# A change to a kernel

A Trainium2 kernel in Tile. Each change is traced through the code before it is run; then its result is given, and at the end why.

## The inputs

From the reference program:

~~~python
D_MODEL = 1024
BATCH = 1
SEQ = 512
DEPTH = 2
N_HEADS = 8
N_KV_HEADS = 2
HEAD_DIM = 64
ATTN_WIDTH = N_HEADS * HEAD_DIM
KV_WIDTH = N_KV_HEADS * HEAD_DIM
WINDOW = 128
BLOCK = 128
ROPE_DIM = HEAD_DIM // 4
ROPE_THETA = 500000.0
CONV_WIDTH = D_MODEL - ATTN_WIDTH
CONV_K = 3
MIX_WIDTH = ATTN_WIDTH + CONV_WIDTH
IN_WIDTH = ATTN_WIDTH + 2 * KV_WIDTH + 3 * CONV_WIDTH
SPLITS = (ATTN_WIDTH, ATTN_WIDTH + KV_WIDTH, ATTN_WIDTH + 2 * KV_WIDTH,
          ATTN_WIDTH + 2 * KV_WIDTH + CONV_WIDTH, ATTN_WIDTH + 2 * KV_WIDTH + 2 * CONV_WIDTH)
N_EXPERT_GROUPS = 4
EXPERTS_PER_GROUP = 8
N_EXPERTS = N_EXPERT_GROUPS * EXPERTS_PER_GROUP
TOP_K = 2
D_EXPERT = 512
MOE_BLOCK = 256
EPS = 1e-6
NEG_INF = -1e30
kernel_name = "hymba_style_hybrid_encoder"
_drawn_inputs = setup_inputs
def setup_inputs(seed: int = 0) -> dict:
    key = jax.random.key(seed)
    ks = jax.random.split(key, 17)
    f32 = jnp.float32
    nrm = lambda k, shape, scale: jax.random.normal(k, shape, f32) * scale
    res_scale = (2.0 * DEPTH) ** -0.5
    return {
        "x": nrm(ks[0], (BATCH, SEQ, D_MODEL), 1.0),
        "norm_mix": 1.0 + nrm(ks[1], (DEPTH, D_MODEL), 0.02),
        "w_in": nrm(ks[2], (DEPTH, D_MODEL, IN_WIDTH), D_MODEL ** -0.5),
        "attn_sink": nrm(ks[3], (DEPTH, N_HEADS), 0.5),
        "conv_w": nrm(ks[4], (DEPTH, CONV_K, CONV_WIDTH), CONV_K ** -0.5),
        "norm_attn_out": 1.0 + nrm(ks[5], (DEPTH, ATTN_WIDTH), 0.02),
        "norm_conv_out": 1.0 + nrm(ks[6], (DEPTH, CONV_WIDTH), 0.02),
        "w_out": nrm(ks[7], (DEPTH, MIX_WIDTH, D_MODEL), MIX_WIDTH ** -0.5 * res_scale),
        "norm_ffn": 1.0 + nrm(ks[8], (DEPTH, D_MODEL), 0.02),
        "w_router_group": nrm(ks[9], (DEPTH, D_MODEL, N_EXPERT_GROUPS), D_MODEL ** -0.5),
        "b_router_group": nrm(ks[10], (DEPTH, N_EXPERT_GROUPS), 0.01),
        "w_router_expert": nrm(ks[11], (DEPTH, D_MODEL, N_EXPERTS), D_MODEL ** -0.5),
        "b_router_expert": nrm(ks[12], (DEPTH, N_EXPERTS), 0.01),
        "w_expert_gate": nrm(ks[13], (DEPTH, N_EXPERTS, D_MODEL, D_EXPERT), D_MODEL ** -0.5),
        "w_expert_up": nrm(ks[14], (DEPTH, N_EXPERTS, D_MODEL, D_EXPERT), D_MODEL ** -0.5),
        "w_expert_down": nrm(ks[15], (DEPTH, N_EXPERTS, D_EXPERT, D_MODEL), D_EXPERT ** -0.5 * res_scale),
        "norm_final": 1.0 + nrm(ks[16], (D_MODEL,), 0.02),
    }
def setup_inputs(seed=0):
    import zlib
    import numpy as np
    out = dict(_drawn_inputs(seed))
    spreads = {}
    factors = {'attn_sink': 8.0,
     'norm_attn_out': 3.4,
     'norm_conv_out': 3.776,
     'norm_ffn': 2.805,
     'b_router_group': 5.68,
     'b_router_expert': 5.755,
     'norm_final': 2.864}
    for name, (base, spread) in spreads.items():
        noise = np.random.default_rng([zlib.crc32(name.encode()), seed]).standard_normal(out[name].shape)
        drawn = base * np.exp(spread * noise) if base else spread * noise
        out[name] = __import__('jax').numpy.asarray(drawn.astype(out[name].dtype))
    for name, factor in factors.items():
        out[name] = (out[name] * factor).astype(out[name].dtype)
    return out
~~~

## The kernel

This version passes the check below. Parts that the changes do not touch are left out, as marked.

~~~python
from contextlib import ExitStack
import numpy as np
import concourse.bass as bass
import concourse.tile as tile
from concourse import mybir
from concourse._compat import with_exitstack
F32 = mybir.dt.float32
F32R = mybir.dt.float32r
BF16 = mybir.dt.bfloat16
I32 = mybir.dt.int32
AF = mybir.ActivationFunctionType
OP = mybir.AluOpType
AX = mybir.AxisListType
P = 128
D = 1024
S = 512
NT = S // P
ND = D // P
DEPTH = 2
H = 8
HD = 64
E = 32
G = 4
EG = 8
DE = 512
NEG = -1e30
EPS = 1e-6
ROPE = 16
HALF = 8
FAR = 65536.0
PAIRS = [r + HALF if r < HALF else r - HALF if r < ROPE else r for r in range(32)]
STATIC = 4
BLOCKS = [
# ... lines 34 to 48 left out
NBLK = len(BLOCKS)
RANK, BASE, SLOTS, OFF, FIRST = [], [], [], [], []
for _b, _blk in enumerate(BLOCKS):
# ... lines 52 to 59 left out
    assert _o == P
assert sorted(RANK) == list(range(E)) and min(SLOTS) == 32 and RANK[:STATIC] == list(range(STATIC))
GROUPS = [(0, 1), (2,), (3, 4), (5, 6), (7, 8), (9, 10), (11, 12), (13,)]
GROUP_OF = {b: j for j, g in enumerate(GROUPS) for b in g}
WHOLE = 3
SUMS = {3: [0], 4: [1, 2], 5: [3, 4]}
MAXB = 32
NROW = 3 + 2 * E
def tiles_of(off, n):
    out = []
    while n:
        w = 128 if n >= 128 else 64 if n >= 64 else 32
        out.append((off, w))
        off, n = off + w, n - w
    return out
# ... lines 75 to 80 left out
C_N = _n
M_N = 2 * S + 3 * P
def shape_constants():
    c = np.zeros((P, C_N), np.float32)
    def put(name, v):
        a, b = _cols[name]
        c[:len(v), a:b] = v
# ... lines 88 to 101 left out
        sel[3 + n * E:3 + n * E + E, 2:] = np.eye(E)
    put("sel", sel)
    put("first", np.eye(E)[:1].T * np.ones((1, E)))
    put("rev", ones * (G - np.arange(G))[None, :])
    a, _ = _cols["rank"]
    c[:E, a] = RANK
    c[:E, a + 1] = force
    c[:E, a + 2] = SLOTS
    m = np.zeros((P, M_N), np.float32)
    pos = np.arange(S, dtype=np.float32)
    inv = np.float32(500000.0) ** (-np.arange(0, ROPE, 2, dtype=np.float32) / np.float32(ROPE))
    ang = pos[:, None] * inv[None, :].astype(np.float32)
    cos, sin = np.cos(ang).astype(np.float32), np.sin(ang).astype(np.float32)
    m[:, :S] = 1.0
    for b in (0, HD):
        for d in range(HALF):
            for r, sign in ((b + d, -1.0), (b + d + HALF, 1.0)):
                m[r, :S] = cos[:, d]
                m[r, S:2 * S] = sign * sin[:, d]
    qi, kj = np.arange(P)[:, None], np.arange(3 * P)[None, :]
    m[:, 2 * S:2 * S + 3 * P] = np.where(np.abs(kj - P - qi) <= P, 0.0, NEG)
    return np.concatenate([c, m], axis=1)
OSPLIT = [(kh, n, kk) for kh in (1, 0) for n in range(2) for kk in range(2)]
STEP = "P P K P S s T0 e T1 t1 n P R t0 w P P V v P P"
LATE = 1
PIN_MOE = NBLK
PINNED = "TG"
HEAD = ("T00 T01 T02 T03 T10 H00 T11 H01 T12 w0 H02 T13 H03 P00 T20 T30 H10 T21 T31 H11 T22 T32 H12 T23 T33 H13 w1 "
        "P01 c0 c1 c2 c3 P10 P11")
HEAD1 = ("f0 f1 f2 w0 T00 T10 H00 T01 T11 H01 f3 T02 T12 H02 T03 T13 H03 w1 P00 T20 T30 H10 T21 T31 H11 P10 "
         "T22 T32 H12 T23 T33 H13 c0 c1 c2 c3 P01 P11")
TURNS = ["BBCCDFBB", "BBBBCCBB"]
AHEAD = [2, 3]
BANKS = [["DF", "AA", "CC", "DF"], ["DF", "AA", "BB", "CC"]]
R_ATT, R_CNV, R_W, R_F, R_L = 0, 4, 8, 20, 28
N4 = 42
N2 = 6
KEEP_MIX, KEEP_OUT, KEEP_ROUTE, KEEP_FIRST, KEEP_SECOND, KEEP_PARTS, KEEP_LATE, KEEP_MOE = 28, 27, 5, 6, 8, 18, 20, 15
class Engine:
    def __init__(self, tc, engine):
        self.tc, self.engine, self.pinned = tc, engine, False
    def __getattr__(self, name):
        fn = getattr(self.engine, name)
        return (lambda *args, **kw: self.tc.keep_in_program_order(fn(*args, **kw))) if self.pinned else fn
@with_exitstack
def trunk(ctx, tc, x_d, norm_mix, w_in, attn_sink, conv_w, norm_attn_out, norm_conv_out, w_out,
          norm_ffn, w_rg, b_rg, w_re, b_re, w_gate, w_up, w_down, norm_final, consts, out, overflow=True):
    nc = tc.nc
    V, A, T, GP = (Engine(tc, e) for e in (nc.vector, nc.scalar, nc.tensor, nc.gpsimd))
    ctx.enter_context(tc.manual_schedule(engines={mybir.EngineType.SP}))
    fix = ctx.enter_context(tc.tile_pool(name="fix", bufs=1))
    t4p = ctx.enter_context(tc.tile_pool(name="t4", bufs=N4))
    t2p = ctx.enter_context(tc.tile_pool(name="t2", bufs=N2))
    smp = ctx.enter_context(tc.tile_pool(name="sm", bufs=1))
    psp = ctx.enter_context(tc.tile_pool(name="ps", bufs=2, space=bass.MemoryType.PSUM))
    def t4(shape, dt=F32):
        return t4p.tile(list(shape), dt, name="t4", tag="t4")
    def t2(shape, dt=F32):
        return t2p.tile(list(shape), dt, name="t2", tag="t2")
    def ps(tag, shape=(P, 512)):
        return psp.tile(list(shape), F32, name=tag, tag=tag, bufs=1 if tag in "DF" else 2)
    def small(name, shape, dt=F32, bufs=1):
        return smp.tile(list(shape), dt, name=name, tag=name, bufs=bufs)
    def f(ap):
        return ap.bitcast(F32)
    todo = []
    live = {}
    mem = {"held": 0, "keep": KEEP_MIX, "routed": -1, "experts": False}
    expert_of = {}
    def rows(w, n):
        return w.rearrange("(k p) c -> p k c", p=P)
    def load(key, shape, src, gate=-1):
        todo.append((key, shape, src, gate))
    FT = [("k", 4), ("v", 5), (("q", 0), 0)]
# ... lines 176 to 180 left out
        for n, (_, c) in enumerate(FT):
# ... lines 182 to 202 left out
    def expert(l, o):
        if (l, o) not in expert_of:
            expert_of[l, o] = nc.values_load(
                perm[l][o:o + 1, 0:1], engines=[mybir.EngineType.SP], min_val=0, max_val=E - 1,
                skip_runtime_bounds_check_because="a permutation of the experts' numbers")
        return expert_of[l, o]
    perm = {}
    def room(key):
        return max(mem["keep"], KEEP_MIX) if key[0] in ("in", "rope", "mask", "out") and mem["experts"] else mem["keep"]
    def pump(most=10 ** 6):
        while most and todo and mem["held"] < N4 - room(todo[-1][0]) and todo[-1][3] <= mem["routed"]:
            key, shape, src, _ = todo.pop()
            if isinstance(src, tuple):
                w, l, o, k0, k1 = src
                if o < STATIC:
                    src = w[l, o][k0:k1]
                else:
                    src = w[l][bass.ds(expert(l, o), 1), k0:k1, :].rearrange("o p f -> (o p) f")
                if len(shape) == 3:
                    src = src.rearrange("(p i) c -> p i c", i=2)
            t = t4(shape)
            nc.sync.dma_start(t[:, S:S + 3 * P] if key[0] == "mask" else t, src)
            live[key] = t
            mem["held"] += 1
            most -= 1
    def keep(n):
        mem["keep"] = n
        pump()
    def done(key):
        del live[key]
        mem["held"] -= 1
        pump()
    x = fix.tile([P, NT, D], F32, name="x")
    cst = fix.tile([P, C_N], F32, name="cst")
    nmix = DEPTH * ND
    npar = nmix + DEPTH * R_L
    par = t2([npar, P])
    sink = fix.tile([P, DEPTH, H], F32, name="sink")
    rb = fix.tile([P, DEPTH, G + E], F32, name="rb")
    wr = fix.tile([P, DEPTH, ND, G + E], F32, name="wr")
    def load_x(t):
        nc.sync.dma_start(x[:, t], x_d[0, t * P:(t + 1) * P, :])
    load_x(0)
    nc.sync.dma_start(cst[:, :P], consts[:, :P])
    nc.sync.dma_start(par[:nmix, :], norm_mix.rearrange("l (r p) -> (l r) p", p=P))
    load_x(1)
    pump(1)
    for t in range(2, NT):
        load_x(t)
    pump(5)
    nc.sync.dma_start(cst[:, P:], consts[:, P:C_N])
    gf = fix.tile([P, DEPTH, ND], F32, name="gf")
    for l in range(DEPTH):
        nc.sync.dma_start(gf[:, l].rearrange("p (c i) -> p c i", i=2), norm_ffn[l].rearrange("(c p i) -> p c i", p=P, i=2))
        b = nmix + l * R_L
        for src, o, n in ((norm_attn_out, R_ATT, 4), (norm_conv_out, R_CNV, 4), (norm_ffn, R_F, ND)):
            nc.sync.dma_start(par[b + o:b + o + n, :], src[l].rearrange("(r p) -> r p", p=P))
        nc.sync.dma_start(par[b + R_W:b + R_W + 12, :], conv_w[l].rearrange("t (r p) -> (t r) p", p=P))
    nc.sync.dma_start(sink, attn_sink[None].broadcast_to([P, DEPTH, H]))
    pump(6)
    nc.sync.dma_start(rb[:, :, :G], b_rg[None].broadcast_to([P, DEPTH, G]))
    nc.sync.dma_start(rb[:, :, G:], b_re[None].broadcast_to([P, DEPTH, E]))
    for l in range(DEPTH):
        nc.sync.dma_start(wr[:, l, :, :G], w_rg[l].rearrange("(k p) e -> p k e", p=P))
        nc.sync.dma_start(wr[:, l, :, G:], w_re[l].rearrange("(k p) e -> p k e", p=P))
    pump()
    def C(name):
        a, b = _cols[name]
        return cst[:, a:b]
    ident, iota = C("id"), C("iota")
    gx = fix.tile([P, DEPTH, ND], F32, name="gx")
    onesf = fix.tile([P, 1], F32, name="onesf")
    V.memset(onesf, 1.0 / 512)
    mhalf = fix.tile([P, 4], F32, name="mhalf")
    V.memset(mhalf, -0.5)
    onesb = fix.tile([P, P], BF16, name="onesb")
    V.memset(onesb, 1.0)
    manyb = fix.tile([P, E], BF16, name="manyb")
    V.memset(manyb, float(E))
    trib = fix.tile([P, P], BF16, name="trib")
    prm = fix.tile([P, npar], F32, name="prm")
    tr = fix.tile([P, NT, 2], F32, name="tr")
    def pin(*engines):
        for e in (V, A, T, GP):
            e.pinned = e in engines
    def late_parameters():
        was = [e for e in (V, A, T, GP) if e.pinned]
        pin(V, T)
        V.tensor_copy(trib, C("tri"))
        V.tensor_copy(tr[:, :, 0], C("tok"))
        pp = ps("F", (P, P))
        T.transpose(pp[:, :npar], par, ident[:npar, :npar])
        V.tensor_copy(prm, pp[:, :npar])
        pin(*was)
    def mixer_norms():
        pp = ps("F", (P, P))
        T.transpose(pp[:, :nmix], par[:nmix], ident[:nmix, :nmix])
        V.tensor_copy(gx.rearrange("p l k -> p (l k)"), pp[:, :nmix])
    def router_weights():
        for l in range(DEPTH):
            was = [e for e in (V, A, T, GP) if e.pinned]
            pin(V, *was)
            V.tensor_tensor(wr[:, l], wr[:, l], prm[:, nmix + l * R_L + R_F:nmix + l * R_L + R_F + ND, None].to_broadcast([P, ND, G + E]),
                            op=OP.mult)
            pin(*was)
    def transpose4(dst, srcs):
        for n, s in enumerate(srcs):
            T.transpose(dst[:, n * P:(n + 1) * P], s, ident)
    def rstd_of(mean, o, engine=GP):
        engine.tensor_scalar(o, mean, EPS, None, op0=OP.add)
        GP.tensor_tensor(o, o, mhalf[:, :o.shape[1]], op=OP.pow)
        return o
    def row_rstd(t, o=None):
        ss = small("ss", [P, 1], bufs=4)
        junk = t2([P, D], BF16)
        A.activation(junk, x[:, t], AF.Square, scale=D ** -0.5, accum_out=ss)
        return rstd_of(ss, small("rstd", [P, 1], bufs=8) if o is None else o)
    def halves_rstd(p):
        ss = small("ssh", [P, 2], bufs=4)
        for n in range(2):
            A.activation(t2([P, 512], BF16), p[n], AF.Square, scale=D ** -0.5, accum_out=ss[:, n:n + 1])
        o = small("rstd", [P, 1], bufs=8)
        GP.tensor_scalar(o, ss[:, 0:1], ss[:, 1:2], EPS, op0=OP.add, op1=OP.add)
        GP.tensor_tensor(o, o, mhalf[:, 0:1], op=OP.pow)
        return o
    def split(src, scale, hi, lo, engine=V):
        if scale is None:
            A.activation(hi, src, AF.Copy)
            engine.tensor_sub(lo, src, f(hi))
        else:
            A.activation(hi, src, AF.Copy, scale=scale)
            V.scalar_tensor_tensor(lo, src, scale, f(hi), op0=OP.mult, op1=OP.subtract)
    def chunk(t, k):
        c = k // 2
        return x[:, t, c * 256:(c + 1) * 256].rearrange("p (q i) -> p i q", i=2)[:, k % 2]
    wsp = {}
    def wsplit(l, n):
        hi, lo = t4([P, ND, P], F32R), t4([P, ND, P], F32R)
        split(live["in", l, n], None, hi, lo, GP if n < 2 and n + l else V)
        wsp[n] = (hi, lo)
        done(("in", l, n))
    def mixer(l, before):
        b0 = nmix + l * R_L
        g_att, g_cnv = prm[:, b0 + R_ATT:b0 + R_ATT + 4], prm[:, b0 + R_CNV:b0 + R_CNV + 4]
        cw = prm[:, b0 + R_W:b0 + R_W + 12].rearrange("p (t c) -> p t c", t=3)
        hhi, hlo = ([t4([P, 2, S], F32R) for _ in range(ND // 2)] for _ in range(2))
        pin(V, A, T)
        def proj(n, p, k0, k1, s=slice(0, S)):
            hi, lo = wsp[n]
            for k in range(k0, k1):
                a, b = hhi[k // 2][:, k % 2, s], hlo[k // 2][:, k % 2, s]
                T.matmul(p[:, s], hi[:, k], a, start=k == 0, stop=False)
                T.matmul(p[:, s], hi[:, k], b, start=False, stop=False)
                T.matmul(p[:, s], lo[:, k], a, start=False, stop=k == ND - 1)
        pp, hp = {}, {}
        rsv = small("rsv", [P, 3, NT])
        tags = list(TURNS[l])
        def stage(what, a, b):
            if what == "f":
                p = before(a)
                if p:
                    A.activation(x[:, a, :512], p[0], AF.Copy)
                    V.tensor_copy(x[:, a, 512:], p[1])
            elif what == "T":
                key = a // 2, b
                if key not in hp:
                    hp[key] = ps(tags.pop(0), (P, 2, 2 * P))
                for i in range(2):
                    T.transpose(hp[key][:, i, a % 2 * P:(a % 2 + 1) * P], x[:, a, (2 * b + i) * P:(2 * b + i + 1) * P], ident)
            elif what == "H":
                p, s = hp.pop((a, b)), slice(a * 2 * P, (a + 1) * 2 * P)
                for i in range(2):
                    split(p[:, i], gx[:, l, 2 * b + i:2 * b + i + 1], hhi[b][:, i, s], hlo[b][:, i, s])
            elif what == "w":
                wsplit(l, a)
            elif what == "P":
                if a not in pp:
                    pp[a] = ps("A")
                proj(a, pp[a], 0, ND, slice(b * 256, b * 256 + 256))
            else:
                A.activation(t2([P, D], BF16), x[:, a], AF.Square, scale=D ** -0.5, accum_out=rsv[:, 0, a:a + 1])
                if a == NT - 1:
                    rstd_of(rsv[:, 0], rsv[:, 1])
                    GP.tensor_mul(rsv[:, 2], rsv[:, 1], rsv[:, 1])
        if l == 0:
            mixer_norms()
        for what in (HEAD, HEAD1)[l].split():
            stage(what[0], int(what[1]), int((what + "0")[2]))
        pin()
        rope, mask = live["rope", l], live["mask", l][:, S:S + 3 * P]
        sq_row = live["mask", l][:, :S]
        cos, sin = rope[:, 0], rope[:, 1]
        st, q = {}, {}
        k2, kl = (t4([P, 2, S], F32R) for _ in range(2))
        v2 = t4([P, NT, 2, 2, HD], F32R)
        yc = [t4([P, 2, S]) for _ in range(2)]
        ya = [t4([P, 2, S]) for _ in range(2)]
        SM, PT, Y = {}, {}, {}
        def half(n):
            return slice(n * HD, (n + 1) * HD)
        pend = []
        def flush():
            while pend:
                pend.pop(0)()
        def normed():
            w = ps("C")
            for t in range(NT):
                T.matmul(w[:, t * P:(t + 1) * P], rsv[:, 1, t:t + 1].to_broadcast([P, P]), ident, start=t == 0,
                         stop=t == NT - 1, skip_group_check=True)
            V.tensor_mul(cos, cos, w)
            V.tensor_mul(sin, sin, w)
            A.activation(sq_row, w, AF.Square)
        pend.append(normed)
        def roped(p, scale, use):
            a, b = t2([P, S]), t2([P, S])
            A.activation(a, p, AF.Copy, scale=scale)
            def rest():
                V.stream_shuffle(b, a, PAIRS)
                GP.tensor_mul(a, a, cos)
                V.tensor_mul(b, b, sin)
                V.tensor_add(a, a, b)
                use(a)
            pend.append(rest)
        def take_k(a):
            for g in range(2):
                r, o = half(g), half(1 - g)
                A.activation(k2[r, g], a[r], AF.Copy)
                V.tensor_sub(kl[r, g], a[r], f(k2[r, g]))
                GP.tensor_copy(k2[o, g], f(k2[r, g]))
                GP.tensor_copy(kl[o, g], f(kl[r, g]))
        def take_q(j, a):
            q[j] = t4([P, 2, S], F32R)
            for hf in range(2):
                r, o = half(hf), half(1 - hf)
                A.activation(q[j][r, hf], a[r], AF.Copy)
                V.tensor_sub(q[j][o, hf], a[r], f(q[j][r, hf]))
        def take_v(a):
            w = ps("A")
            transpose4(w, [a[:, t * P:(t + 1) * P] for t in range(NT)])
            w = w.rearrange("p (t g c) -> p t g c", t=NT, g=2)
            for t in range(NT):
                split(w[:, t], rsv[:, 1, t:t + 1], v2[:, t, :, 0], v2[:, t, :, 1])
        def take(what, p):
            if what == "k":
                roped(p, 1.0, take_k)
            elif what == "v":
                a = t2([P, S])
                A.activation(a, p, AF.Copy)
                pend.append(lambda: take_v(a))
            elif what[0] == "q":
                roped(p, HD ** -0.5, lambda a: take_q(what[1], a))
            elif what[0] == "u":
                st["u"] = t2([P, S])
                V.tensor_mul(st["u"], p, sq_row)
            elif what[0] == "c":
                cu = t4([P, S + 2])
                GP.memset(cu[:, 0:1], 0.0)
                GP.memset(cu[:, S + 1:S + 2], 0.0)
                c, v = what[1], st["u"]
                V.tensor_mul(cu[:, 1:S + 1], p, v)
                A.activation(v, cu[:, 1:S + 1], AF.Copy, scale=cw[:, 1, c:c + 1])
                V.scalar_tensor_tensor(v, cu[:, 0:S], cw[:, 0, c:c + 1], v, op0=OP.mult, op1=OP.add)
                V.scalar_tensor_tensor(v, cu[:, 2:S + 2], cw[:, 2, c:c + 1], v, op0=OP.mult, op1=OP.add)
            else:
                c = what[1]
                V.tensor_mul(yc[c // 2][:, c % 2], p, st["u"])
                sums("c", c, yc[c // 2][:, c % 2])
        ssp = ps("F", (P, 2, NT))
        sqs = t4([P, 2, S])
        def sums(kind, c, y):
            n = 0 if kind == "c" else 1
            if c == 0:
                A.activation(sqs[:, n], y, AF.Square)
                return
            sq = t2([P, S])
            A.activation(sq, y, AF.Square)
            GP.tensor_add(sqs[:, n], sqs[:, n], sq)
            if c < 3:
                return
            def rest():
                for t in range(NT):
                    T.matmul(ssp[:, n, t:t + 1], sqs[:, n, t * P:(t + 1) * P], onesf, start=n == 0 and t == 0,
                             stop=True, skip_group_check=True)
            pend.append(rest)
        def half_rstd(n):
            if n not in rr_of:
                flush()
                o = small("rr", [P, NT], bufs=2)
                if n:
                    rstd_of(ssp[:, n], o, V)
                else:
                    V.tensor_mul(o, ssp[:, n], rsv[:, 2])
                    rstd_of(o, o, V)
                    V.tensor_mul(o, o, rsv[:, 1])
                rr_of[n] = o
            return rr_of[n]
        def span(i):
            return max(i - 1, 0), min(i + 1, NT - 1)
        def scores(u):
            j, i = u
            k0, k1 = span(i)
            w = (k1 - k0 + 1) * P
            nb = small("nb", [P, 4, 2], bufs=3)
            sm = t4([P, 2, 3 * P])
            sp = []
            for hf in range(2):
                s = ps("C")
                g, qs, ks = j // 2, slice(i * P, (i + 1) * P), slice(k0 * P, (k1 + 1) * P)
                T.matmul(s[:, :w], q[j][:, hf, qs], k2[:, g, ks], start=True, stop=False)
                T.matmul(s[:, :w], q[j][:, hf, qs], kl[:, g, ks], start=False, stop=True)
                sp.append(s)
            SM[u] = (sm, nb, sp)
        def greatest(u):
            j, i = u
            k0, k1 = span(i)
            w, m0 = (k1 - k0 + 1) * P, (k0 - i + 1) * P
            sm, nb, sp = SM[u]
            for hf in range(2):
                h = 2 * j + hf
                V.tensor_tensor_reduce(sm[:, hf, :w], sp[hf][:, :w], mask[:, m0:m0 + w], 1.0,
                                       sink[:, l, h:h + 1], OP.add, OP.max, nb[:, 0, hf:hf + 1])
            V.tensor_scalar(nb[:, 1], nb[:, 0], -1.0, None, op0=OP.mult)
            V.tensor_add(nb[:, 3], sink[:, l, 2 * j:2 * j + 2], nb[:, 1])
        def exps(u):
            k0, k1 = span(u[1])
            w = (k1 - k0 + 1) * P
            sm, nb, _ = SM[u]
            for hf in range(2):
                A.activation(sm[:, hf, :w], sm[:, hf, :w], AF.Exp, bias=nb[:, 1, hf:hf + 1],
                             accum_out=nb[:, 2, hf:hf + 1])
            A.activation(nb[:, 3], nb[:, 3], AF.Exp)
        def normalise(u):
            k0, k1 = span(u[1])
            w = (k1 - k0 + 1) * P
            sm, nb, _ = SM[u]
            V.tensor_add(nb[:, 2], nb[:, 2], nb[:, 3])
            V.reciprocal(nb[:, 2], nb[:, 2])
            for hf in range(2):
                V.tensor_scalar(sm[:, hf, :w], sm[:, hf, :w], nb[:, 2, hf:hf + 1], None, op0=OP.mult)
        def turn(u, hf):
            k0, k1 = span(u[1])
            n = k1 - k0 + 1
            if hf == 0:
                PT[u] = t4([P, 2, 3 * P], F32R), t4([P, 2, 3 * P], F32R), {}
            w = PT[u][2][hf] = ps("B")
            transpose4(w, [SM[u][0][:, hf, b * P:(b + 1) * P] for b in range(n)])
        def turned(u, hf):
            k0, k1 = span(u[1])
            n = k1 - k0 + 1
            split(PT[u][2][hf][:, :n * P], None, *(m[:, hf, :n * P] for m in PT[u][:2]))
            if hf:
                del SM[u]
        def values(u):
            j, i = u
            k0, k1 = span(i)
            hi, lo, _ = PT.pop(u)
            y, g = ps("D", (P, 2, P)), j // 2
            Y[u] = y
            for b in range(k1 - k0 + 1):
                c = slice(b * P, (b + 1) * P)
                T.matmul(y, v2[:, k0 + b, g].rearrange("p a c -> p (a c)"), hi[:, :, c], start=b == 0, stop=False,
                         skip_group_check=True)
                T.matmul(y[:HD], v2[:, k0 + b, g, 0], lo[:, :, c], start=False, stop=b == k1 - k0, skip_group_check=True)
        def valued(u):
            j, i = u
            y, s = Y.pop(u), slice(i * P, (i + 1) * P)
            yl = small("yl", [P, P])
            for hf in range(2):
                A.activation(yl[half(hf)], y[HD:, hf], AF.Copy)
                V.tensor_add(ya[j // 2][half(hf), j % 2, s], y[:HD, hf], yl[half(hf)])
            if i == NT - 1:
                sums("a", j, ya[j // 2][:, j % 2])
                del q[j]
        units = {}
        for j in range(4):
            for i in range(NT):
                units[4 + 4 * j + i] = (j, i)
        def step(n, parts, ahead, before):
            a, b = units.get(n), units.get(n - 1)
            for what in STEP.split():
                m = what[0]
                if m == "P":
                    parts.pop(0)()
                elif m == "K":
                    before()
                elif m == "R" and n != 1:
                    flush()
                elif m == "w":
                    ahead()
                elif m in "Ssen" and a:
                    {"S": scores, "s": greatest, "e": exps, "n": normalise}[m](a)
                elif m in "Tt" and b:
                    {"T": turn, "t": turned}[m](b, int(what[1]))
                elif m in "Vv" and b:
                    {"V": values, "v": valued}[m](b)
        wo, rr_of, yhi, ylo = {}, {}, {}, {}
        def ysplit(kh, c):
            n = c // 2
            if c % 2 == 0:
                yhi[kh, n], ylo[kh, n] = (t4([P, 2, S], F32R) for _ in range(2))
            y, g = ((ya, g_att), (yc, g_cnv))[kh]
            split(y[n][:, c % 2], g[:, c:c + 1], yhi[kh, n][:, c % 2], ylo[kh, n][:, c % 2])
        def osplit(kh, n, kk):
            hi, lo = t4([P, 2, S], F32R), t4([P, 2, S], F32R)
            split(live["out", l, kh, n, kk], None, hi, lo, GP)
            wo[kh, n, kk] = (hi, lo)
            done(("out", l, kh, n, kk))
        nf = len(FT)
        PINS = [dict(T=T, V=V, A=A, G=GP)[c] for c in PINNED]
        pin(*PINS)
        def last():
            pass
        for n in range(nf):
            p = pp[n] if n in pp else ps("A")
            def ahead():
                if n + 2 < nf:
                    pin(*(PINS if n >= 2 else [V, A, T]))
                    wsplit(l, n + 2)
                    pin(*PINS)
                else:
                    osplit(*OSPLIT[n + 2 - nf])
                if l == 0 and n == 2:
                    late_parameters()
                if l == 0 and n == 10:
                    router_weights()
            def part(k):
                if n not in pp:
                    proj(n, p, k, k + 1)
                if n == nf - 1 and k > 4:
                    ysplit(1, k - 5)
            step(n, [lambda k=k: part(k) for k in range(ND)], ahead, last)
            def last(n=n, p=p):
                take(FT[n][0], p)
                del wsp[n]
# ... lines 637 to 640 left out
        def out_part(kh, n, t, rr):
            p = ps("A")
            s = slice(t * P, (t + 1) * P)
            def part(k0, k1):
                for k in range(k0, k1):
                    hi, lo = wo[kh, n, k // 2]
                    yh, yl = (m[kh, k // 2][:, k % 2, s] for m in (yhi, ylo))
                    T.matmul(p, yh, hi[:, k % 2], start=k == 0, stop=False)
                    T.matmul(p, yh, lo[:, k % 2], start=False, stop=False)
                    T.matmul(p, yl, hi[:, k % 2], start=False, stop=k == 3)
                if k1 == 4:
                    xs = x[:, t, n * 512:(n + 1) * 512]
                    V.scalar_tensor_tensor(xs, p, rr()[:, t:t + 1], xs, op0=OP.mult, op1=OP.add)
            return part
        def out_group(*a):
            out_part(*a)(0, 4)
# ... lines 657 to 666 left out
        def ra():
            return half_rstd(1)
# ... lines 669 to 672 left out
        for t in range(e):
# ... lines 674 to 684 left out
            rt.mean(t)
        pin(T, A, GP)
        part = out_part(0, 0, e, ra)
        part(0, 2)
# ... lines 689 to 691 left out
        part(2, 4)
        pin(T, A, GP, V)
        for kh in range(2):
            rt.logits(e - 1, kh)
# ... lines 696 to 713 left out
        rt.ranks(e)
        counts(rt.st)
        rt.gather(e - 1, 1)
        for kh in range(2):
            rt.gather(e, kh)
        return rt.st
    def router(l):
        L = small("L", [P, NT, G + E])
# ... lines 722 to 731 left out
        rk = ps("D", (P, NT, E))
        xp, xt, lg, pg = {}, {}, [], {}
        ss2 = small("ss2", [P, 2])
        class rt:
            def mean(t, n=None):
                if n is None:
                    row_rstd(t, tr[:, t, 1:2])
                    return
                junk = t2([P, 512], BF16)
                A.activation(junk, x[:, t, n * 512:(n + 1) * 512], AF.Square, scale=D ** -0.5, accum_out=ss2[:, n:n + 1])
                if n:
                    o = tr[:, t, 1:2]
                    GP.tensor_scalar(o, ss2[:, 0:1], ss2[:, 1:2], EPS, op0=OP.add, op1=OP.add)
                    GP.tensor_tensor(o, o, mhalf[:, 0:1], op=OP.pow)
            def turn(t, kh):
                p = ps("B")
                transpose4(p, [x[:, t, (kh * 4 + k) * P:(kh * 4 + k + 1) * P] for k in range(4)])
                xp[t, kh] = p
            def taken(t, kh, engine=A):
                xt[t, kh] = t2([P, 4, P])
                p = xp.pop((t, kh)).rearrange("p (k t) -> p k t", k=4)
                if engine is A:
                    A.activation(xt[t, kh], p, AF.Copy)
                else:
                    V.tensor_copy(xt[t, kh], p)
            def logits(t, kh):
                if not lg:
                    lg.append(ps("C", (P, NT, G + E)))
                w = xt.pop((t, kh))
                for k in range(4):
                    T.matmul(lg[0][:, t], w[:, k], wr[:, l, kh * 4 + k], start=t == 0 and kh == 0 and k == 0,
                             stop=kh == 1 and k == 3, skip_group_check=True)
            def choose(t):
                V.scalar_tensor_tensor(L[:, t], lg[0][:, t], tr[:, t, 1:2], rb[:, l], op0=OP.mult, op1=OP.add)
                w = small("w4", [P, 2, G], bufs=2)
                V.tensor_reduce(v[:, 0, t:t + 1], L[:, t, :G], axis=AX.X, op=OP.max)
                V.scalar_tensor_tensor(w[:, 0], L[:, t, :G], v[:, 0, t:t + 1], rev, op0=OP.is_ge, op1=OP.mult)
                V.tensor_reduce(v[:, 3, t:t + 1], w[:, 0], axis=AX.X, op=OP.max)
                V.tensor_scalar(w[:, 1], rev, v[:, 3, t:t + 1], 1.0, op0=OP.is_equal, op1=OP.subtract)
                V.scalar_tensor_tensor(me[:, t].rearrange("p (g e) -> p g e", g=G),
                                       w[:, 1, :, None].to_broadcast([P, G, EG]), -NEG,
                                       L[:, t, G:].rearrange("p (g e) -> p g e", g=G), op0=OP.mult, op1=OP.add)
                V.max(m8[:, t], me[:, t])
                V.max_index(i8[:, t], m8[:, t], me[:, t])
                V.tensor_scalar(oh1[:, t], io32, i8[:, t, 0:1], None, op0=OP.is_equal)
                V.scalar_tensor_tensor(ab[:, t], io32, i8[:, t, 1:2], oh1[:, t], op0=OP.is_equal, op1=OP.add)
            def ranks(t):
                V.tensor_scalar(far[:, t], ab[:, t, :n0], -FAR, FAR, op0=OP.mult, op1=OP.add)
                for u in range(t):
                    T.matmul(rk[:, t], onesb, ab[:, u], start=u == 0, stop=False)
                T.matmul(rk[:, t], trib, ab[:, t], start=t == 0, stop=True)
                for e in range(n0):
                    V.tensor_scalar(oh[:, t, OFF[e]:OFF[e] + SLOTS[e]], iota[:, :SLOTS[e]], rk[:, t, e:e + 1],
                                    far[:, t, e:e + 1], op0=OP.subtract, op1=OP.is_equal)
                V.tensor_scalar(oh2[:, t], io32, i8[:, t, 1:2], None, op0=OP.is_equal)
            def gather(t, kh):
                if t == 0:
                    pg[kh] = ps("FC"[kh], (P, 4, P))
                for k in range(4):
                    T.matmul(pg[kh][:, k], chunk(t, kh * 4 + k), oh[:, t], start=t == 0 and k == 0,
                             stop=t == NT - 1, skip_group_check=True)
            st = dict(ranks=ranks, gather=gather, pg=pg, L=L, v=v, oh1=oh1, oh2=oh2, wk=wk, me=me, ge=ge, rks=rks, gt=gt, ab=ab, m8=m8, oh=oh, rk=rk)
        return rt
    def counts(q):
        ab = q["ab"]
        a0 = _cols["rank"][0]
        p = ps("B", (P, 4 + E))
        kc, kr = p[:, :4], p[:, 4:]
        T.matmul(kc[:E, 0:1], ident[:E, :E], cst[:E, a0 + 1:a0 + 2], start=True, stop=False)
        for t in range(NT):
            T.matmul(kc[:E, 0:1], ab[:, t], manyb[:, 0:1], start=False, stop=t == NT - 1)
        T.matmul(kr[:E], C("first")[:E], C("force")[:E], start=True, stop=False)
        for t in range(NT):
            T.matmul(kr[:E], manyb, ab[:, t], start=False, stop=t == NT - 1)
        q.update(kc=kc, kr=kr)
    def order(l, q):
# ... lines 808 to 811 left out
        above = small("above", [E, E], BF16)
        V.tensor_scalar(above, kr[:E], sc[:, 0:1], None, op0=OP.is_lt)
        rp = ps("B", (P, E))
        T.matmul(rp, onesb[:E], above, start=True, stop=True)
        mt = small("mt", [E, E])
        V.tensor_scalar(mt, rp[:E], cst[:E, a0:a0 + 1], None, op0=OP.is_equal)
        pf = small("pf", [E, E])
        V.tensor_tensor(pf, mt, iota[:E, :E], op=OP.mult)
        V.tensor_reduce(sc[:, 1:2], pf, axis=AX.X, op=OP.add)
        pm = small("perm", [E, 1], I32, bufs=2)
        V.tensor_copy(pm, sc[:, 1:2])
        perm[l] = pm
        mem["routed"] = l
        q.update(sc=sc, mt=mt)
    def route(l, q):
        v, rk, rks, ge, sv, mt = q["v"], q["rk"], q["rks"], q["ge"], q["me"], q["mt"]
        V.tensor_copy(rks, rk)
        bp = ps("D", (P, 3, E))
        for n, name in enumerate(("slots", "base", "order")):
            T.matmul(bp[:, n], C(name)[:E].to_broadcast([E, P]), mt, start=True, stop=True)
        bc = [bp[:, n, None, :].to_broadcast([P, NT, E]) for n in range(3)]
        V.tensor_tensor(ge, rks, bc[0], op=OP.is_ge)
        V.scalar_tensor_tensor(sv, ge, FAR, rks, op0=OP.mult, op1=OP.add)
        V.tensor_tensor(sv, sv, bc[1], op=OP.add)
        for t in range(NT):
            for n, oh in ((0, q["oh1"]), (1, q["oh2"])):
                V.tensor_tensor_reduce(q["wk"][:, t], sv[:, t], oh[:, t], 1.0, 0.0, OP.mult, OP.add, v[:, 16 + n, t:t + 1])
        rows_b = small("rowsb", [P, 2, E])
        V.tensor_copy(rows_b[:, 0], bp[:, 0])
        V.tensor_copy(rows_b[:, 1], bp[:, 2])
        q.update(rows=rows_b)
    def gates(q):
        v, wk, m8 = q["v"], q["wk"], q["m8"]
        def col(n):
            return v[:, n, :]
        w = small("g4", [P, NT, G])
        V.tensor_tensor(w, q["L"][:, :, :G], v[:, 0, :, None].to_broadcast([P, NT, G]), op=OP.subtract)
        A.activation(w, w, AF.Exp)
        V.tensor_tensor(col(8), m8[:, :, 1], m8[:, :, 0], op=OP.subtract)
        A.activation(col(8), col(8), AF.Exp)
        V.tensor_reduce(col(1), w, axis=AX.X, op=OP.add)
        V.reciprocal(col(2), col(1))
        V.tensor_scalar(col(9), col(8), 1.0, None, op0=OP.add)
        V.reciprocal(col(9), col(9))
        V.tensor_tensor(col(10), col(2), col(9), op=OP.mult)
        V.tensor_tensor(col(11), col(10), col(8), op=OP.mult)
        gt = q["gt"]
        io32 = iota[:, None, :E].to_broadcast([P, NT, E])
        ob = q["rows"][:, 1, None, :].to_broadcast([P, NT, E])
        for n, oh in ((0, q["oh1"]), (1, q["oh2"])):
            V.tensor_tensor(wk, oh, ob, op=OP.mult)
            V.tensor_reduce(col(18 + n), wk, axis=AX.X, op=OP.add)
            V.tensor_tensor(wk, io32, v[:, 18 + n, :, None].to_broadcast([P, NT, E]), op=OP.is_equal)
            V.tensor_tensor(gt if n == 0 else wk, wk, v[:, 10 + n, :, None].to_broadcast([P, NT, E]), op=OP.mult)
        V.tensor_add(gt, gt, wk)
        return gt
    def past(q):
        ab, sc = q["ab"], q["sc"]
        cn = ps("B", (P, 4))
        a0 = _cols["rank"][0]
        for t in range(NT):
            T.matmul(cn[:E, 0:1], ab[:, t], onesb[:, 0:1], start=t == 0, stop=t == NT - 1)
        T.matmul(cn[:E, 1:2], q["mt"], cst[:E, a0 + 2:a0 + 3], start=True, stop=True)
        V.tensor_copy(sc[:, 3:4], cn[:E, 1:2])
        V.tensor_tensor(sc[:, 2:3], cn[:E, 0:1], sc[:, 3:4], op=OP.subtract)
        V.tensor_scalar(sc[:, 5:6], sc[:, 2:3], 0.0, None, op0=OP.is_gt)
        for b in range(1, 4):
            V.tensor_scalar(sc[:, 6:7], sc[:, 2:3], float(P * b), None, op0=OP.is_gt)
            V.tensor_tensor(sc[:, 5:6], sc[:, 5:6], sc[:, 6:7], op=OP.add)
        nbb = t2([E, P])
        V.tensor_copy(nbb, sc[:, 5:6].to_broadcast([E, P]))
        return nbb
    def places(q, nbb):
        v, oh1, oh2, wk = (q[n] for n in ("v", "oh1", "oh2", "wk"))
        def col(n):
            return v[:, n, :]
        bp = ps("B", (P, E + 1))
        T.matmul(bp, nbb, C("below")[:E], start=True, stop=True)
        bs = small("bs", [P, E + 1])
        V.tensor_copy(bs, bp)
        rb_ = small("rowso", [P, E])
        V.scalar_tensor_tensor(rb_, bs[:, :E], float(P), q["rows"][:, 0], op0=OP.mult, op1=OP.subtract)
        V.tensor_scalar(rb_, rb_, 1.0, None, op0=OP.add)
        ov = q["me"]
        V.tensor_tensor(ov, q["rks"], rb_[:, None, :].to_broadcast([P, NT, E]), op=OP.add)
        V.tensor_tensor(ov, ov, q["ge"], op=OP.mult)
        for n, oh in ((0, oh1), (1, oh2)):
            V.tensor_tensor(wk, oh, ov, op=OP.mult)
            V.tensor_reduce(col(20 + n), wk, axis=AX.X, op=OP.add)
            V.tensor_scalar(col(20 + n), col(20 + n), -1.0, None, op0=OP.add)
# ... lines 902 to 905 left out
        V.tensor_reduce(et, eb, axis=AX.X, op=OP.add)
# ... lines 907 to 910 left out
    def spill(l, q, et, nblk):
        v, xs = q["v"], q["xs"]
        def col(n):
            return v[:, n, :]
        jc = small("jc", [P, 1])
        V.memset(jc, 0.0)
        wbuf = [t4([P, D]) for _ in range(4)]
        with tc.If(nblk > 0), tc.For_i(0, nblk, 1):
            e1 = small("e1", [1, MAXB])
            V.tensor_scalar(e1, iota[0:1, :MAXB], jc[0:1, 0:1], None, op0=OP.is_equal)
            V.tensor_tensor(e1, e1, et, op=OP.mult)
            ef = small("ef", [1, 1])
            V.tensor_reduce(ef, e1, axis=AX.X, op=OP.add)
# ... lines 924 to 928 left out
            js = small("js", [P, 1])
            V.tensor_scalar(js, jc, float(P), None, op0=OP.mult)
            for n in range(2):
                V.tensor_scalar(sl[:, n], col(20 + n), js, None, op0=OP.subtract)
            oh = t2([P, NT, P], F32R)
            og = t2([P, NT, P])
            wk1 = t2([P, NT, P])
            for t in range(NT):
                V.tensor_scalar(oh[:, t], iota[:, :P], sl[:, 0, t:t + 1], None, op0=OP.is_equal)
                V.tensor_scalar(wk1[:, t], iota[:, :P], sl[:, 1, t:t + 1], None, op0=OP.is_equal)
                V.tensor_scalar(og[:, t], f(oh[:, t]), v[:, 10, t:t + 1], None, op0=OP.mult)
                V.scalar_tensor_tensor(og[:, t], wk1[:, t], v[:, 11, t:t + 1], og[:, t], op0=OP.mult, op1=OP.add)
                V.tensor_tensor(oh[:, t], f(oh[:, t]), wk1[:, t], op=OP.add)
            hg, hr = t4([P, ND, P]), t4([P, D])
            for n in range(2):
                p = ps("B")
                for t in range(NT):
                    for i in range(2):
                        T.matmul(p, oh[:, t], xs[t][i][:, n * 4:(n + 1) * 4].rearrange("p c q -> p (c q)"),
                                 start=t == 0 and i == 0, stop=t == NT - 1 and i == 1)
                V.tensor_copy(hr[:, n * 512:(n + 1) * 512], p)
            so = small("so", [P, 2])
# ... lines 951 to 953 left out
                p = ps("B")
# ... lines 955 to 958 left out
            pg, pu = ps("A"), ps("A")
# ... lines 960 to 970 left out
            p = ps("B")
# ... lines 972 to 984 left out
                p = ps("B")
# ... lines 986 to 994 left out
    def moe(l, before):
        hg, tg, yy, ohq = {}, {}, {}, {}
        g_ffn = gf[:, l]
        st = {}
        def onehot(j):
            b, w = GROUPS[j][0], len(GROUPS[j]) * P
            sq = small("sq", [P, 2, NT], bufs=2)
            GP.tensor_scalar(sq, q["v"][:, 16:18, :], -float(b * P), None, op0=OP.add)
            oh = t4([P, NT, 2 * P], F32R)
            io = iota[:, :w]
            for t in range(NT):
                V.tensor_scalar(oh[:, t, :w], io, sq[:, 0, t:t + 1], None, op0=OP.is_equal)
                V.scalar_tensor_tensor(oh[:, t, :w], io, sq[:, 1, t:t + 1], f(oh[:, t, :w]), op0=OP.is_equal, op1=OP.add)
            ohq[j] = oh
        def gather1(b, c0, c1):
            if c0 == 0:
                hg[b] = t4([P, ND, P])
            j = GROUP_OF[b]
            s = (b - GROUPS[j][0]) * P
            for c in range(c0, c1, 2):
                p = ps("B", (P, 2, P))
                for cc in range(2):
                    for t in range(NT):
                        T.matmul(p[:, cc], chunk(t, c + cc), f(ohq[j][:, t, s:s + P]), start=t == 0, stop=t == NT - 1)
                for cc in range(2):
                    A.activation(hg[b][:, c + cc], p[:, cc], AF.Copy, scale=g_ffn[:, c + cc:c + cc + 1])
        def parts(t):
            xt = x[:, t].rearrange("p (c q i) -> p c i q", c=4, i=2)
            hi, lo = t4([P, 4, 2, P], F32R), t4([P, 4, 2, P], F32R)
            A.activation(hi, xt, AF.Copy)
            V.tensor_sub(lo, xt, f(hi))
            q["xs"][t] = [m.rearrange("p c i q -> p (c i) q") for m in (hi, lo)]
        def gather(j, c):
            b, w = GROUPS[j][0], len(GROUPS[j]) * P
            if c % 4 == 0:
                hg.setdefault(b, []).append(t4([P, 4, 2 * P]))
            p = ps("B", (P, 2, 2 * P))
            for cc in range(2):
                for t in range(NT):
                    for i in range(2):
                        T.matmul(p[:, cc, :w], q["xs"][t][i][:, c + cc], ohq[j][:, t, :w], start=t == 0 and i == 0,
                                 stop=t == NT - 1 and i == 1)
            for cc in range(2):
                A.activation(hg[b][c // 4][:, c % 4 + cc, :w], p[:, cc, :w], AF.Copy, scale=g_ffn[:, c + cc:c + cc + 1])
        def hidden(b, k):
            if b < WHOLE:
                return hg[b][:, k]
            b0 = GROUPS[GROUP_OF[b]][0]
            return hg[b0][k // 4][:, k % 4, (b - b0) * P:(b - b0 + 1) * P]
        def table():
            tab = st["tab"] = t2([P, NT, NROW], F32R)
            V.tensor_copy(tab[:, :, 0:2], tr)
            V.tensor_sub(tab[:, :, 2], tr[:, :, 1], f(tab[:, :, 1]))
            V.tensor_copy(tab[:, :, 3:3 + E], st["gt"])
            V.tensor_sub(tab[:, :, 3 + E:], st["gt"], f(tab[:, :, 3:3 + E]))
        def rows_of(j):
            w = len(GROUPS[j]) * P
            p = ps("B", (P, 2 * P))
            for t in range(NT):
                T.matmul(p[:NROW, :w], st["tab"][:, t], ohq[j][:, t, :w], start=t == 0, stop=t == NT - 1)
            st["rows"] = t2([NROW, 2 * P])
            A.activation(st["rows"][:, :w], p[:NROW, :w], AF.Copy)
        def slots(j):
            m = len(GROUPS[j])
            p = ps("B", (P, 2, 2 + E))
            for n in range(m):
                T.matmul(p[:, n], st["rows"][:, n * P:(n + 1) * P], C("sel")[:NROW], start=True, stop=True)
            g = small("tg", [P, 2, 3], bufs=4)
            V.tensor_copy(g[:, :m, :2], p[:, :m, :2])
            for n, b in enumerate(GROUPS[j]):
                tg[b] = g[:, n]
                for o in range(FIRST[b], FIRST[b] + len(BLOCKS[b])):
                    for s, w in tiles_of(OFF[o], SLOTS[o]):
                        V.tensor_copy(g[s:s + w, n, 2:3], p[s:s + w, n, 2 + o:3 + o])
# ... lines 1069 to 1072 left out
            pg, pu = ps("A"), ps("A")
# ... lines 1074 to 1091 left out
            p = ps("B")
# ... lines 1093 to 1112 left out
        def combine(b, t, tags="DF"):
            yhi, ylo, gm = yy[b]
            for n in range(2):
                s = slice(n * 512, (n + 1) * 512)
                p = ps(tags[n])
                T.matmul(p, gm[:, t * P:(t + 1) * P], yhi[:, s], start=True, stop=False)
                T.matmul(p, gm[:, t * P:(t + 1) * P], ylo[:, s], start=False, stop=True)
                V.tensor_add(x[:, t, s], x[:, t, s], p)
        sums = {}
        def begin(t):
            sums[t] = [ps(tag) for tag in BANKS[l][t]]
            for n in range(2):
                T.matmul(sums[t][n], ident, x[:, t, n * 512:(n + 1) * 512], start=True, stop=False)
        def finish(t):
            yhi, ylo, gm = yy[NBLK - 1]
            if t not in sums:
                begin(t)
            for n in range(2):
                s = slice(n * 512, (n + 1) * 512)
                T.matmul(sums[t][n], gm[:, t * P:(t + 1) * P], yhi[:, s], start=False, stop=False)
                T.matmul(sums[t][n], gm[:, t * P:(t + 1) * P], ylo[:, s], start=False, stop=True)
            return sums[t]
# ... lines 1135 to 1141 left out
        def rest():
            route(l, q)
            onehot(0)
            st["gt"] = gates(q)
            table()
        def first():
            gather1(1, 0, 2)
            rows_of(0)
            gather1(1, 2, 4)
            slots(0)
        def both(*what):
            return lambda: [fn() for fn in what]
        def all_parts():
            mem["keep"] = KEEP_PARTS
            for t in range(NT):
                parts(t)
# ... lines 1158 to 1201 left out
    def nothing(t):
        pass
    before = nothing
    for l in range(DEPTH):
        before = moe(l, before)
# ... lines 1207 to 1219 left out
_INS = ["x", "norm_mix", "w_in", "attn_sink", "conv_w", "norm_attn_out", "norm_conv_out", "w_out", "norm_ffn",
        "w_router_group", "b_router_group", "w_router_expert", "b_router_expert", "w_expert_gate", "w_expert_up",
        "w_expert_down", "norm_final"]
_OUTS = [((1, S, D), "float32")]
def build(shapes, **kw):
    import concourse.bacc as _bacc
    nc = _bacc.Bacc("TRN2", target_bir_lowering=False, num_devices=1)
    args = []
    for name in _INS + ["consts"]:
        args.append(nc.dram_tensor(f"in_{name}_dram", shapes[f"in_{name}_dram"], F32, kind="ExternalInput").ap())
    for i, (shape, dtype) in enumerate(_OUTS):
        args.append(nc.dram_tensor(f"out_{i}_dram", shape, mybir.dt.from_np(np.dtype(dtype)), kind="ExternalOutput").ap())
    with tile.TileContext(nc, schedule_with_timeline_sim=True) as tc:
        trunk(tc, *args, **kw)
    return nc
def kernel(**inputs):
    from concourse.bass_utils import run_bass_kernel_spmd as _run
    arrays = {f"in_{name}_dram": np.ascontiguousarray(inputs[name]) for name in _INS}
    arrays["in_consts_dram"] = shape_constants()
    nc = build({k: a.shape for k, a in arrays.items()})
    res = _run(nc, [arrays], core_ids=[0])
    return res.results[0]["out_0_dram"]
~~~

## The check

Each version is built for the chip and then run in the instruction-level simulator with its race detector on. The run must end, and the outputs must be finite and agree with the reference within bounds. A version can fail by a data race, a semaphore race, a deadlock, NaN or inf, wrong values, a read of memory that it has not written, or a refusal by the build. The simulator fills memory that was never written with NaN and refuses most reads of bytes that still belong to an earlier tile. Tile gives a tile its slot at its first write; tiles of one tag take their slots in the order in which the code first writes them, while other ready work may be reordered; a deadlock over slots is found when the kernel is built. The race detector takes semaphore waits and drains, with what follows from them, as order. Queue order serves between TensorE's matmuls and transposes, except in the row-tile case below; on another engine it does not order a compute instruction's write after an earlier compute instruction's read, whatever the distance. It also counts as data races, when nothing orders them, two engines on one PSUM bank and 32-partition quadrant, reads included; two matmuls from different row tiles of one tiling mode into one bank and quadrant; and two Pool instructions in which different Q7 cores both read or both write the same 16 partitions, the cores being counted from each operand's start partition. A wait on an engine's compute instruction covers its earlier compute instructions. Most reads of SBUF or PSUM bytes last written under another tensor's name are refused, padding included.

## Change 1, to the kernel above

~~~diff
--- before.py
+++ after.py
@@ -126,10 +126,10 @@
 LATE = 1
 PIN_MOE = NBLK
 PINNED = "TG"
-HEAD = ("T00 T01 T02 T03 T10 H00 T11 H01 T12 w0 H02 T13 H03 P00 T20 T30 H10 T21 T31 H11 T22 T32 H12 T23 T33 H13 w1 "
-        "P01 c0 c1 c2 c3 P10 P11")
+HEAD = ("z40 T00 T01 T02 T03 z08 T10 H00 T11 H01 T12 w0 H02 T13 H03 w1 z16 P00 T20 T30 H10 T21 T31 H11 T22 T32 H12 T23 T33 "
+        "H13 P01 P10 P11")
 HEAD1 = ("f0 f1 f2 w0 T00 T10 H00 T01 T11 H01 f3 T02 T12 H02 T03 T13 H03 w1 P00 T20 T30 H10 T21 T31 H11 P10 "
-         "T22 T32 H12 T23 T33 H13 c0 c1 c2 c3 P01 P11")
+         "T22 T32 H12 T23 T33 H13 P01 P11")
 TURNS = ["BBCCDFBB", "BBBBCCBB"]
 AHEAD = [2, 3]
 BANKS = [["DF", "AA", "CC", "DF"], ["DF", "AA", "BB", "CC"]]
@@ -232,6 +232,7 @@
         del live[key]
         mem["held"] -= 1
         pump()
+    fix.tile([P, 32], F32, name="gap")
     x = fix.tile([P, NT, D], F32, name="x")
     cst = fix.tile([P, C_N], F32, name="cst")
     nmix = DEPTH * ND
@@ -277,6 +278,7 @@
     V.memset(mhalf, -0.5)
     onesb = fix.tile([P, P], BF16, name="onesb")
     V.memset(onesb, 1.0)
+    A.activation(small("ss", [P, 1], bufs=4), onesf, AF.Copy)
     manyb = fix.tile([P, E], BF16, name="manyb")
     V.memset(manyb, float(E))
     trib = fix.tile([P, P], BF16, name="trib")
@@ -371,8 +373,11 @@
                     T.transpose(hp[key][:, i, a % 2 * P:(a % 2 + 1) * P], x[:, a, (2 * b + i) * P:(2 * b + i + 1) * P], ident)
             elif what == "H":
                 p, s = hp.pop((a, b)), slice(a * 2 * P, (a + 1) * 2 * P)
+                g = [gx[:, l, 2 * b + i:2 * b + i + 1] for i in range(2)]
                 for i in range(2):
-                    split(p[:, i], gx[:, l, 2 * b + i:2 * b + i + 1], hhi[b][:, i, s], hlo[b][:, i, s])
+                    A.activation(hhi[b][:, i, s], p[:, i], AF.Copy, scale=g[i])
+                for i in range(2):
+                    V.scalar_tensor_tensor(hlo[b][:, i, s], p[:, i], g[i], f(hhi[b][:, i, s]), op0=OP.mult, op1=OP.subtract)
             elif what == "w":
                 wsplit(l, a)
             elif what == "P":
@@ -380,14 +385,19 @@
                     pp[a] = ps("A")
                 proj(a, pp[a], 0, ND, slice(b * 256, b * 256 + 256))
             else:
-                A.activation(t2([P, D], BF16), x[:, a], AF.Square, scale=D ** -0.5, accum_out=rsv[:, 0, a:a + 1])
-                if a == NT - 1:
-                    rstd_of(rsv[:, 0], rsv[:, 1])
-                    GP.tensor_mul(rsv[:, 2], rsv[:, 1], rsv[:, 1])
-        if l == 0:
-            mixer_norms()
+                z = ps("D", (P, P))
+                for _ in range(10 * a + b):
+                    T.matmul(z, onesb, onesb, start=True, stop=True)
+        def squares():
+            junk = t2([P, D], BF16)
+            for t in range(NT):
+                A.activation(junk, x[:, t], AF.Square, scale=D ** -0.5, accum_out=rsv[:, 0, t:t + 1])
+            rstd_of(rsv[:, 0], rsv[:, 1])
+            GP.tensor_mul(rsv[:, 2], rsv[:, 1], rsv[:, 1])
         for what in (HEAD, HEAD1)[l].split():
             stage(what[0], int(what[1]), int((what + "0")[2]))
+            if l == 0 and what == "z40":
+                mixer_norms()
         pin()
         rope, mask = live["rope", l], live["mask", l][:, S:S + 3 * P]
         sq_row = live["mask", l][:, :S]
@@ -453,7 +463,8 @@
                 roped(p, HD ** -0.5, lambda a: take_q(what[1], a))
             elif what[0] == "u":
                 st["u"] = t2([P, S])
-                V.tensor_mul(st["u"], p, sq_row)
+                A.activation(st["u"], p, AF.Copy)
+                GP.tensor_mul(st["u"], st["u"], sq_row)
             elif what[0] == "c":
                 cu = t4([P, S + 2])
                 GP.memset(cu[:, 0:1], 0.0)
@@ -585,8 +596,10 @@
                     parts.pop(0)()
                 elif m == "K":
                     before()
-                elif m == "R" and n != 1:
+                elif m == "R" and n > 2:
                     flush()
+                elif m == "R" and n == 1:
+                    squares()
                 elif m == "w":
                     ahead()
                 elif m in "Ssen" and a:
@@ -595,6 +608,8 @@
                     {"T": turn, "t": turned}[m](b, int(what[1]))
                 elif m in "Vv" and b:
                     {"V": values, "v": valued}[m](b)
+            if n == 2:
+                flush()
         wo, rr_of, yhi, ylo = {}, {}, {}, {}
         def ysplit(kh, c):
             n = c // 2
~~~

### Trace

1. The hunks, in order.
- `HEAD` gains `z40`, `z08`, `z16`, moves `w1` ahead of `P00`, and drops `c0..c3`. `HEAD1` drops `c0..c3`.
- `fix` gains a tile `gap`, [P, 32] F32, 128 bytes per partition, that no line accesses.
- A ScalarE copy of `onesf` goes into an `ss` tile.
- Stage `H` issues both ScalarE halves, then both VectorE halves.
- The final `else` of `stage` becomes 10a+b matmuls of `onesb` into tag "D". The squares move to `squares()`, with one shared `junk` (tag t2). `mixer_norms()` moves behind `z40`.
- Take "u": ScalarE copy from PSUM, then a Pool multiply by `sq_row`.
- `step`: `R` flushes only for n > 2, `R` at n = 1 runs `squares()`, and step 2 ends with `flush()`.

2. Parsing of the `z` entries. `stage(what[0], int(what[1]), int((what + "0")[2]))` gives (4,0), (0,8) and (1,6), so 40, 8 and 16 matmuls. No `c` entry remains in either string, so the `else` branch gets only `z`.

3. The `z` tiles on tag "D", which has one bank. Does a later D tile collide? `TURNS[0]` is "BBCCDFBB": T00 to T03 pop B, B, C, C; T20 pops D; T21 pops F; T22 and T23 pop B. T10 to T13 reuse the keys (0, b). The code's order of D first writes is z40, z08, z16, T20, and T is pinned by `pin(V, A, T)`. No line reads `z`, so each release waits only on TensorE work already issued. The writes are [P, P] fp32, 512 bytes, in one bank, full rows, with `start=True, stop=True`. Operands are bf16 in SBUF and `onesb` is memset earlier under that name. T20's transposes overwrite what H10 later reads. Nothing from `z` reaches a result.

4. `mixer_norms` after z40. It uses tag F and writes `gx` through VectorE. The first reader is H00, later in both code and pinned order. F is freed by that copy before T21 takes it. For l = 1, `gx` was already filled for both layers by `nmix` columns.

5. `w1` earlier. It splits `live["in", 0, 1]` into two t4 tiles, low half on Pool because n + l = 1. All eight `hhi`/`hlo` tiles have their first write by H03, and `w1` comes after H03 in both strings, so the t4 first-write order is unchanged. `done` and its pump come after the same set. ScalarE now takes `w1` before H10; its input is a DMA independent of H10. No cycle appears.

6. Stage H. Per bank the order is now A0, A1, V0, V1. V0 reads `f(hhi[b][:, 0, s])` written by A0, and the bank is shared by two engines. The Trainium skill's PSUM page says two engines on one bank and quadrant collide even at disjoint columns, so V0 must also be ordered against A1. Tile tracks PSUM dependencies per bank, so V0 waits for A1. The product and subtraction are the same as in `split`.

7. Deferred squares: who reads `rsv` before it is written? The readers are `normed`, `take_v` and `half_rstd`.
- n = 0: `R` does nothing; `pend` = [normed].
- n = 1: `K` takes "k", adding its `rest`; `R` runs `squares()`, which writes `rsv[:, 0]` in four columns, then `rsv[:, 1]` and `rsv[:, 2]` on Pool.
- n = 2: `K` takes "v", adding `take_v`; `R` does nothing; the end flushes normed, rest of k, take_v in that order.
- n = 3: `K` takes q0 and `R` flushes it into `q[0]`.
- n = 4: scores of unit (0, 0) read `q[0]`, `k2` and `kl`, all written; n = 5 reads `v2`.
Every reader follows its writer. `cos` and `sin` are scaled before k's rest uses them.

8. `sq_row` for "u". It is written by `normed` at the end of step 2. FT starts k, v, q0, so "u" can be taken no earlier than n = 4, after q0 at n = 3; the rest of FT is left out, but no position before index 3 is open. The Pool operands are `st["u"]` and `sq_row`, both SBUF; PSUM is read only by ScalarE. Partitions start at 0 on all operands, so core k keeps its own 16. Take "c" on VectorE reads `st["u"]` after the Pool write, a tracked dependency.

9. The t2 slots, six. In layer 0: `par` lives until `late_parameters` at n = 2. First writes in order are ka (n = 1 K), junk (n = 1 R), va (n = 2 K), kb (flush). With `par` that is at most five at once, even if nothing is freed. The shared `junk` is written four times by ScalarE and read by none, so only write order matters, which Tile tracks. Does a slot wait form a ring? Not with five of six.

10. PSUM tag A, two banks. HEAD fills pp[0] and pp[1]; step 2's p takes pp[0]'s bank (freed by the k copy at n = 1). `take_v` at the end of step 2 takes pp[1]'s bank, freed by the v copy at n = 2 K. Step 3's p needs the `take_v` bank or p2's, whichever frees first; in the code p2 is read only at n = 3 K. The `take_v` bank frees when `split` on ScalarE and VectorE ends; it needs `rsv[:, 1]` and no later TensorE work. The pinned TensorE queue therefore proceeds. Tag C: `normed` takes one bank long after H02 and H03 freed theirs; scores start at n = 4.

11. The t4 order at n = 2. `wsplit(l, 4)` and its pumped load now precede `k2`, `kl` and `v2`. Live non-load tiles: 8 of `hhi`/`hlo`, up to 8 weight halves, then 3, so 19 against the 28 kept free by `KEEP_MIX`. This closes by count.

12. Pool pinned order ("TG"). `squares`' Pool operations come at n = 1, before k's `GP.tensor_mul(a, a, cos)` at the flush. They wait on ScalarE squares of `x`, which is complete after HEAD. In layer 1 the `f` stages write `x` on ScalarE and VectorE first; `squares` follows them in code. The later VectorE update of `x` in `out_part` gets its tracked order after these reads.

13. The `ss` write: `onesf` is memset before it, shape [P, 1] fp32, tag and bufs match `row_rstd`. It is never read. `gap` has no write and no read, so no unwritten byte is fetched. Its growth is 128 bytes; the total cannot be formed, since `C_N` and several small tiles are left out.

14. Weighing. No certain fault was found. The riskiest new access is `normed` and `take_v` reading `rsv[:, 1]` after the move, closed by `elif m == "R" and n == 1: squares()` ahead of the flush at n = 2. Residual risk lies in space for `gap` and in unseen lines of FT. The forecast is a pass.

Verdict before the run: it passes the check (chance of passing: 89 in 100).

### Result

The version passed the check. It also gave the right result on a Trainium2 chip.

## Why change 1 passed

A near version deadlocked:

~~~text
DeadlockException: Deadlock detected!
Tile jc_11486 (needed by I-11487, InstMemset from kernel.py::931) is waiting for a slot of tag 'jc' (without tag= or offset=, a tile's tag is its name) of pool 'sm' (bufs=1); all of that tag's slots are held by jc_5706.
Tile B_211 (needed by I-212, InstMatmult from kernel.py::145) is waiting for a slot of tag 'B' (without tag= or offset=, a tile's tag is its name) of pool 'ps' (bufs=2); all of that tag's slots are held by B_199, B_202.
If the tiles on a line above must be live at the same time, raise bufs= for their tag or give some of them another tag.
  line 1254, in kernel: nc = build({k: a.shape for k, a in arrays.items()})
[cut]
~~~

From that version to this one:

~~~diff
--- before.py
+++ after.py
@@ -386,5 +386,5 @@
                 proj(a, pp[a], 0, ND, slice(b * 256, b * 256 + 256))
             else:
-                z = ps("B", (P, P))
+                z = ps("D", (P, P))
                 for _ in range(10 * a + b):
                     T.matmul(z, onesb, onesb, start=True, stop=True)
~~~

`z08` stands in `HEAD` after `T03` and before `T10`, on a TensorE queue held in program order by `pin(V, A, T)`. What keeps it safe is `z = ps("D", (P, P))`. `TURNS[0]` is "BBCCDFBB", so T00 to T03 take B, B, C, C, and D is first popped by T20, after all three `z` entries. When `z08` starts, the one D slot was last used by `z40`, which no line reads; its release waits only for earlier matmuls. `z16` follows `z08` in the same way.

With `ps("B", (P, P))`, T00 and T01 hold both B slots. They are released only after H00 and H01 have read them. H00 needs the second half of its tile, which T10 writes, and T10 stands behind `z08` in the pinned order. `z08` therefore waits for a slot that only later work on its own queue can free.

That is the message's line: `B_211`, needed by an `InstMatmult`, waits while `B_199` and `B_202` hold both slots; these are likely `z08`, T00 and T01. The `jc` line is likely a knock-on wait, since `spill` is untouched between the versions.

The rule of slots at first write and in code order comes from the check; the cycle comes from the code. The build found it, so the near version reached no chip.

The trace in hindsight. The forecast was right. Step 3 decided it: it ran the tags by hand, "T20 pops D", and found that a `z` release "waits only on TensorE work already issued". With the tag B, `z08` would instead need a slot held by T00 or T01, whose release waits for H00 or H01. Recounted: 40, 8 and 16 matmuls; five of six t2 slots in layer 0 up to the flush of n = 2. The 19 t4 tiles of step 11 are an upper count: at the flush of n = 2 only `wsp` 2, 3 and 4 remain, six halves, so 17. Step 9 did not count layer 1's t2 slots; the pass settles that, and the space for `gap` that step 13 could not total. Step 8 rested on the left-out rest of `FT` only beyond index 2, which its argument did not need.

To carry over. When scratch matmuls are put into a program-ordered TensorE stream, check that not every slot of their PSUM tag is then held by a tile whose release needs a later instruction of that same stream.
